# A change to a kernel

A Trainium2 kernel in raw Bass. Each change is traced through the code before it is run; then its result is given, and at the end why.

## The inputs

From the reference program:

~~~python
D_MODEL = 1024
BATCH = 1
SEQ = 1024
DEPTH = 2
GRID_W = 64
CTX_LEN = 256
EPS = 1e-6
Q_BLOCK = 128
ROPE_THETA = 10000.0
F32 = jnp.float32
POOL_WINDOWS = (2, 4, 8, 16)
POOL_GROUP = D_MODEL // 8
POOL_WIDTH = POOL_GROUP * len(POOL_WINDOWS)
DIFF_HEADS = 4
DIFF_HEAD_DIM = 64
DIFF_V_DIM = 2 * DIFF_HEAD_DIM
DIFF_QK_WIDTH = DIFF_HEADS * 2 * DIFF_HEAD_DIM
DIFF_WIDTH = DIFF_HEADS * DIFF_V_DIM
AB_IN_WIDTH = POOL_WIDTH + 2 * DIFF_QK_WIDTH + DIFF_WIDTH
AB_OUT_WIDTH = POOL_WIDTH + DIFF_WIDTH
MLA_HEADS = 16
MLA_NOPE = 64
MLA_ROPE = 32
MLA_QK = MLA_NOPE + MLA_ROPE
MLA_V = 64
MLA_Q_RANK = 384
MLA_KV_RANK = 256
FFN_HIDDEN = -(-(8 * D_MODEL) // (3 * 256)) * 256
N_AB = (DEPTH + 1) // 2
N_MLA = DEPTH // 2
kernel_name = "hybrid_pool_diffattn_mla_prefix_dit"
~~~

The reference program's inputs, by name, type and shape:

~~~text
x: float32 [1, 1024, 1024]
c: float32 [1, 1024]
ctx: float32 [1, 256, 1024]
c_ctx: float32 [1024]
mod_w: float32 [2, 1024, 6144]
mod_b: float32 [2, 6144]
norm_mix_g: float32 [2, 1024]
norm_ffn_g: float32 [2, 1024]
ffn_w_gate: float32 [2, 1024, 2816]
ffn_w_up: float32 [2, 1024, 2816]
ffn_w_down: float32 [2, 2816, 1024]
ab_w_in: float32 [1, 1024, 2048]
ab_w_out: float32 [1, 1024, 1024]
pool_w: float32 [1, 4, 128, 128]
pool_scale: float32 [1, 512]
diff_q_norm_g: float32 [1, 64]
diff_k_norm_g: float32 [1, 64]
diff_lam_q1: float32 [1, 64]
diff_lam_k1: float32 [1, 64]
diff_lam_q2: float32 [1, 64]
diff_lam_k2: float32 [1, 64]
diff_subln_g: float32 [1, 128]
mla_w_dq: float32 [1, 1024, 384]
mla_q_lat_g: float32 [1, 384]
mla_w_uq: float32 [1, 384, 1536]
mla_w_dkv: float32 [1, 1024, 288]
mla_kv_lat_g: float32 [1, 256]
mla_w_ukv: float32 [1, 256, 2048]
mla_q_norm_g: float32 [1, 96]
mla_k_norm_g: float32 [1, 96]
mla_w_out: float32 [1, 1024, 1024]
~~~

## The kernel

This version passes the check below. Parts that the changes do not touch are left out, as marked.

~~~python
from contextlib import ExitStack
import numpy as np
import concourse.bass as bass
from concourse import mybir
F32 = mybir.dt.float32
F32R = mybir.dt.float32r
ALU = mybir.AluOpType
ACT = mybir.ActivationFunctionType
AX = mybir.AxisListType
D = 1024
KT = D // 128
LAT, CTX = 1024, 256
# ... lines 13 to 20 left out
Q_RANK, KV_RANK = 384, 256
# ... lines 22 to 26 left out
BANK = 512
CHUNKS = ((0, 512), (512, 512), (1024, 256))
RANGES = ((0, LAT, 0), (LAT, T, 1))
TT = T // 128
QT = LAT // 128
VEC = {}
def _vec_columns():
    at = 0
# ... lines 35 to 76 left out
def load_block(e, sp, p, i, j, src):
    sp.wait_ge(e.split_done, p.number(i, j) + 1)
    s = p.slots[j]
    sp.dma_start(e.raw[:, s, 0:src.shape[1]], src).then_inc(e.raw_full[s], 16)
def settle_pool(e):
    e.nc.gpsimd.tensor_tensor(e.spare[:, 0:1], e.ident[:, 0:1], e.ident[:, 0:1], ALU.mult)
def split_block(e, pool, p, i, j, n):
# ... lines 84 to 87 left out
    nc.gpsimd.tensor_scalar(e.whi[:, s, 0:n], e.raw[:, s, 0:n], 1.0, 1.0, ALU.mult, ALU.mult).then_inc(e.split_hi, 1)
    pool.wait_ge(e.split_hi, num + 1)
    nc.gpsimd.tensor_tensor(e.wlo[:, s, 0:n], e.raw[:, s, 0:n], e.whi[:, s, 0:n].bitcast(F32),
# ... lines 91 to 100 left out
    at = 0
# ... lines 102 to 109 left out
def weight_pairs(e, s, m, acts, kt=KT):
    w = lambda buf, k: buf[:, s, k * m:(k + 1) * m]
    return [(w(e.whi, k), w(e.wlo, k), *acts(k)) for k in range(kt)]
def attention0(e, qs, ks, vs, P, p1, pt, o_sb, sq, tmp, ahi, alo, pooled, mixp, w_out):
    nc, S = e.nc, e.scratch
    N, PT, RING_P = 10 * HEADS0, 6, 6
    PAIR_COUNT, PERIODS = 5 * HEADS0, 10 * HEADS0 + 12
    first_unit = [sum(len(PAIRS0[y % 5]) for y in range(J)) for J in range(PAIR_COUNT + 1)]
    with ExitStack() as ctx:
# ... lines 119 to 126 left out
        M0, CB, M1, TB, OB = 0, 2 * BANK, 2 * BANK + 2 * CTX, 5 * BANK, 7 * BANK
# ... lines 128 to 164 left out
        def tbank(x):
            return TB + turn_index[x] % 2 * BANK
        def tiles(h, p):
            return 2 * p, 2 * p + 1
        with nc.Block() as block:
# ... lines 170 to 310 left out
            def _(act):
# ... lines 312 to 328 left out
                def copy(x):
# ... lines 330 to 336 left out
                    nc.scalar.activation(pt[:, u % PT, :], e.ps[:, tbank(x):tbank(x) + BANK], ACT.Copy).then_inc(s["copy"], 1)
                def copy_out(J):
# ... lines 339 to 342 left out
                    nc.scalar.activation(o_sb[:, h % 2, 256 * p:256 * p + 256], e.ps[:, OB:OB + 256], ACT.Copy).then_inc(s["out"], 1)
                def normed(h, p):
                    x = 5 * h + p
                    act.wait_ge(s["tmp"], x + 1)
                    nc.scalar.activation(ahi[:, h, 256 * p:256 * p + 256], tmp[:, x % 2, :], ACT.Copy).then_inc(s["nhi"], 1)
# ... lines 348 to 480 left out
    for at, a, n in POOL_SEGS:
        sp.dma_start(u[:, g, at:at + n], e.scratch["u0"][g, :, a:a + n]).then_inc(e.pool_in[g], 16)
def pool_mixer(e, ahi, alo, residual, x_dram, pooled, parts, weights):
# ... lines 484 to 487 left out
    with ExitStack() as ctx:
# ... lines 489 to 494 left out
        with nc.Block() as block:
# ... lines 496 to 568 left out
            def _(act):
                act.wait_ge(e.pool_w, 16)
                nc.scalar.activation(minus[:], pw[:], ACT.Copy, scale=-1.0).then_inc(s["minus"], 1)
                for g, w in enumerate(WINDOWS):
                    nc.scalar.activation(scaled[:, g, :], pw[:, g, :], ACT.Copy, scale=1.0 / w).then_inc(s["scaled"], 1)
                for g in range(G):
                    x = VEC["pool_scale"][0] + g
                    for c, (a, w) in enumerate(CHUNKS):
                        act.wait_ge(s["y"], 3 * g + c + 1)
                        nc.scalar.activation(ahi[:, g, a:a + w], e.ps[:, (g % 2) * 3 * BANK + a:(g % 2) * 3 * BANK + a + w],
                                             ACT.Copy, scale=e.vec[:, x:x + 1]).then_inc(s["hi"], 1)
def heads1(e, cqh, cql, ckh, ckl, krt, ssb, spare):
    nc, S = e.nc, e.scratch
    KQ, KK = Q_RANK // 128, KV_RANK // 128
    NQ = HEADS1 * QK1
    OUTS, VOUTS = 8, 4
# ... lines 585 to 588 left out
        at, taken = taken, taken + n
# ... lines 590 to 593 left out
    ssr, epsq, epsk, wc, sw, rc = view(TT), view(QT), view(TT), view(TT), view(TT), view(TT)
    ssq, ssk, sdq, sdk, rq = view(HEADS1), view(HEADS1), view(HEADS1), view(HEADS1), view(HEADS1)
    rk, rkr = view(2, HEADS1), view(2, HEADS1)
    at = (TT + 1) * ROPE
    krot = e.squares[:, at:at + TT * ROPE].rearrange("p (t f) -> p t f", f=ROPE)
    with ExitStack() as ctx:
        sb, sem = e.phase(ctx)
        kn, wqh = sb("h1_kn", [128, 4, NQ], F32), sb("h1_wqh", [128, 3, KQ, BANK], F32R)
        wkh, wkl = sb("h1_wkh", [128, 4, KK, BANK], F32R), sb("h1_wkl", [128, 4, KK, BANK], F32R)
        vout = sb("h1_vout", [128, VOUTS, BANK], F32)
        even = sb("h1_even", [QK1, OUTS // 2, BANK], F32)
        assert nc.sbuf_base <= e.ahead_at
        at = e.ahead_at + 16 * NQ
        qn = e.ahead
        wql = nc.alloc_sbuf_tensor_at("h1_wql", [128, 3, KQ, BANK], F32R, offset=at)
        odd = nc.alloc_sbuf_tensor_at("h1_odd", [QK1, OUTS // 2, BANK], F32, offset=at + 12 * KQ * BANK)
        at += 12 * KQ * BANK + 2 * OUTS * BANK
# ... lines 611 to 613 left out
        s = {x: sem("h1_" + x) for x in (
            "cons", "whi", "wlo", "tab", "pre", "sw", "rc", "prep", "unitq", "unitk", "unitv", "sqq", "sqk", "ssq", "ssk",
            "sdq", "sdk", "rq", "rk", "rkr", "qs", "ks", "ra", "qrot", "kr", "turn", "out0", "out1", "vout")}
        wfull = [sem(f"h1_wfull{x}") for x in range(7)]
        stored = [sem(f"h1_stored{x}") for x in range(OUTS)]
        vstored = [sem(f"h1_vstored{x}") for x in range(VOUTS)]
        QB, KB, VBANK, TB = 0, 3 * BANK, (5 * BANK, 2 * BANK), 6 * BANK
        WORDER = (("q", 0), ("k", 0), ("q", 1), ("k", 1), ("q", 2), ("k", 2), ("k", 3))
        def raw(x):
            kind, n = WORDER[x]
            rows = KQ if kind == "q" else KK
            return qn[:, x % 4, 0:rows * BANK].rearrange("p (k f) -> p k f", f=BANK)
        def weight(x, low):
            kind, n = WORDER[x]
            return ((wqh, wql), (wkh, wkl))[kind == "k"][low][:, n, :, :]
        def split_at(kind, n):
            return WORDER.index((kind, n)) + 1
# ... lines 631 to 641 left out
        def turn_bank(n):
            if WIDE <= n < WIDE + 8 or n >= LAST:
                return (TB, TB + BANK, QB, QB + BANK)[(n - WIDE) % 4]
            return TB + n % 2 * BANK
        def store(n):
            which, g = turn_source(n)
            u8 = n % 8
            to = S[which + "1"][2 * u8:2 * u8 + 2, :, 256 * g:256 * g + 256].rearrange("h d t -> d h t")
# ... lines 650 to 655 stand in the diff
            @block.sync
            def _(sp):
                sp.dma_start(tk, e.dram["rope_tab"]).then_inc(s["cons"], 16)
                sp.dma_start(gr, e.dram["rope_g"]).then_inc(s["cons"], 16)
                for x, (kind, n) in enumerate(WORDER):
# ... lines 661 to 667 stand in the diff
                def store_turn(t, u):
                    n = turn_number(t, u)
                    if n is None:
# ... lines 671 to 675 left out
                def store_v(t, half):
                    n = 2 * t + half
                    sp.wait_ge(s["vout"], n + 1)
                    sp.dma_start(S["v1"][t, :, half * BANK:(half + 1) * BANK], vout[:, n % VOUTS, :]).then_inc(vstored[n % VOUTS], 16)
# ... lines 680 to 695 left out
                e.stored, e.vstored = [(x, 16 * (TURNS // OUTS)) for x in stored], [(x, 16 * (2 * TT // VOUTS)) for x in vstored]
# ... lines 697 to 738 left out
            def _(pe):
                def project(out, t, ch, cl, wh, wl, n, kt):
                    a = slice(t * 128, (t + 1) * 128)
# ... lines 742 to 748 stand in the diff
                        pe.wait_ge(s["vout"], 2 * t)
# ... lines 750 to 756 stand in the diff
                        pe.wait_ge(s["out0"], WIDE // 2 + 4)
                        pe.wait_ge(s["out1"], WIDE // 2 + 4)
                    at = key_bank(t) + n * BANK
# ... lines 760 to 773 stand in the diff
                        return
                    which, g = turn_source(n)
                    src = (qn, kn)[which == "k"]
                    if n % 8 == 0:
# ... lines 778 to 791 left out
                filler(e, pe, VBANK[0], 4)
# ... lines 793 to 814 left out
                        turn(t, u)
                pe.wait_ge(s["vout"], 2 * TT)
                filler(e, pe, VBANK[0], 3)
            @block.scalar
# ... lines 819 to 824 stand in the diff
                    if n is None or n % 2:
                        return
                    which, g = turn_source(n)
                    act.wait_ge(s["turn"], n + 1)
                    if n >= OUTS:
                        act.wait_ge(stored[n % OUTS], 16 * (n // OUTS))
                    nc.scalar.activation(turned(n), e.ps[0:QK1, turn_bank(n):turn_bank(n) + BANK],
                                         ACT.Copy, scale=(qg, kg)[which == "k"][:, 0:1]).then_inc(s["out0"], 1)
# ... lines 833 to 848 left out
                def root_q(t):
# ... lines 850 to 852 left out
                    nc.scalar.activation(sdq, ssq, ACT.Sqrt, bias=epsq[:, t:t + 1], scale=1.0 / QK1).then_inc(s["sdq"], 1)
                def root_k(t):
                    act.wait_ge(s["ssk"], t + 1)
                    if t:
                        act.wait_ge(s["rk"], t)
                    nc.scalar.activation(sdk, ssk, ACT.Sqrt, bias=epsk[:, t:t + 1], scale=1.0 / QK1).then_inc(s["sdk"], 1)
                def value_out(t, n):
                    u = 2 * t + n
# ... lines 861 to 867 stand in the diff
                act.wait_ge(s["pre"], 5)
                nc.scalar.activation(sw, wc, ACT.Sqrt).then_inc(s["sw"], 1)
                act.wait_ge(s["rc"], 1)
                for t in range(TT - 1):
# ... lines 872 to 895 left out
                    out(TT - 1, u)
                for t in (TT, TT + 1):
                    for u in range(8):
                        out(t, u)
# ... lines 900 to 906 stand in the diff
                    if n is None or n % 2 == 0:
                        return
                    which, g = turn_source(n)
                    dve.wait_ge(s["turn"], n + 1)
# ... lines 911 to 942 left out
                def scale_k(t):
# ... lines 944 to 951 left out
                        dve.wait_ge(s["turn"], 16 * (t // 2) - 16)
                    nc.vector.tensor_tensor(kn[:, t % 4, :].rearrange("p (h d) -> p h d", d=QK1)[:, :, 0:NOPE],
                                            e.ps[:, key_bank(t):key_bank(t) + 2 * BANK].rearrange("p (h d) -> p h d", d=NOPE),
# ... lines 955 to 960 stand in the diff
                nc.vector.tensor_scalar(epsq, ssb[:, 16:16 + QT], 1.0 / Q_RANK, EPS, ALU.mult, ALU.add).then_inc(s["pre"], 1)
                nc.vector.tensor_tensor(krb_sq(krt, sq), krt, krt, ALU.mult).then_inc(s["pre"], 1)
                dve.wait_ge(s["pre"], 5)
# ... lines 964 to 966 left out
                nc.vector.tensor_reduce(ssr, krb_sq(krt, sq), AX.X, ALU.add).then_inc(s["pre"], 1)
                dve.wait_ge(s["pre"], 9)
                nc.vector.tensor_scalar(ssr, ssr, 1.0 / QK1, EPS, ALU.mult, ALU.add).then_inc(s["pre"], 1)
# ... lines 970 to 976 stand in the diff
                for t in range(TT - 1):
                    out(t, 0)
                    if t:
# ... lines 980 to 1006 left out
    for name, at, n, done in (("k1", 0, T, e.stage_k), ("q1", T, LAT, e.stage_q)):
        sp.dma_start(e.stage[0:QK1, at:at + n], e.scratch[name][bass.ds(h, 1), :, :].rearrange("o p t -> p (o t)")).then_inc(done, 16)
def attention1(e, oh, ol, residual, mixp, w_out, ring_at):
    nc, S = e.nc, e.scratch
    with ExitStack() as ctx:
# ... lines 1012 to 1015 left out
        p = sb("a1_p", [128, 2, LAT], F32)
        ph, pl = sb("a1_ph", [128, 2, LAT], F32R), sb("a1_pl", [128, 2, LAT], F32R)
        raw, rec, whole = sb("a1_raw", [128, LAT], F32), sb("a1_recip", [64, LAT], F32), sb("a1_whole", [128, LAT], F32)
# ... lines 1019 to 1022 left out
        s = {x: sem("a1_" + x) for x in ("begun", "unit", "zero", "qkhi", "qkact", "qklo", "vhi", "vlo", "v0", "v1", "rows", "aux", "auxr", "neg", "st", "exp", "pl",
                                         "pv", "raw", "sums", "cols", "row", "rec", "last", "whole", "ohi", "out", "x")}
        OB, XB = 4 * BANK, 6 * BANK
        KS, MAXES = TT, 20
# ... lines 1027 to 1041 left out
        def walk(eng, step):
            def head(h, par, tiles, more=True):
                for kk in range(KS):
# ... lines 1045 to 1050 left out
        with nc.Block() as block:
            @block.sync
            def _(sp):
                free_at_start(sp, [(s["auxr"], 2), (s["exp"], 8), (s["pv"], 2), (s["raw"], 1),
# ... lines 1055 to 1059 left out
                def values(h, par, first=False):
                    if not first:
                        sp.wait_ge(s["pv"], h * KS - KS + 2)
                    sp.dma_start(whole_values(par), S["v1"][:, :, bass.ds(h * VD1, VD1)].rearrange("t p v -> p t v")).then_inc(s[f"v{par}"], 16)
                def reciprocals(g):
                    sp.wait_ge(s["raw"], g + 2)
                    sp.dma_start(sums[:, :], raw[64:65, :].rearrange("o (p x) -> o p x", p=128)).then_inc(s["sums"], 16)
# ... lines 1067 to 1086 left out
                sp.wait_ge(s["st"], 2 * KS * HEADS1)
# ... lines 1088 to 1092 left out
            def _(pe):
# ... lines 1094 to 1127 left out
                def scores(h, par, kk, x):
                    k, a = h * KS + kk, x * BANK
# ... lines 1130 to 1137 left out
                def value(h, par, kk, x):
                    k, a = h * KS + kk, x * BANK
                    if kk == 0 and x == 0:
                        pe.wait_ge(s["vlo"], h + 1)
                        pe.wait_ge(s["raw"], h + 1)
# ... lines 1143 to 1146 left out
                    nc.tensor.matmul(e.ps[:, o:o + BANK], vone, h_, start=kk == 0, stop=False)
                    nc.tensor.matmul(e.ps[0:VD1, o:o + BANK], vl, h_, start=False, stop=False)
                    last = nc.tensor.matmul(e.ps[:, o:o + BANK], vone, l_, start=False, stop=kk == KS - 1)
                    if x == 1:
# ... lines 1151 to 1156 stand in the diff
                        elif more:
                            scores(h + 1, 1 - par, 0, x)
                        for u in units[x:x + 1]:
# ... lines 1160 to 1166 left out
                for u in range(AUX):
                    if u == MAXES:
                        filler(e, pe, 0, 2)
                    aux(0, 0, u, True)
# ... lines 1171 to 1177 stand in the diff
                filler(e, pe, XB, 13)
            def place(buf, par, tile):
                return buf[64 * par:64 * par + 64, bass.ds(tile, 1), 0:LAT].rearrange("p o t -> p (o t)")
            @block.vector
            def _(dve):
# ... lines 1183 to 1220 left out
                def values_low(g, par):
                    dve.wait_ge(s["vhi"], g + 1)
                    nc.vector.tensor_tensor(low_values(par), whole_values(par), high_values(par).bitcast(F32), ALU.subtract)\
                      .then_inc(s["vlo"], 1)
                def high_parts(h, g, par):
                    if not isinstance(h, int) or h:
                        dve.wait_ge(s["st"], h * 2 * KS)
# ... lines 1228 to 1244 left out
                def recip_last(g, x):
                    if x == 0:
                        dve.wait_ge(s["raw"], g + 2)
                        dve.wait_ge(s["whole"], g + 1)
                    nc.vector.reciprocal(rec[:, x * 128:(x + 1) * 128], raw[64:128, x * 128:(x + 1) * 128]).then_inc(s["last"], 1)
                def divide(g, par):
                    dve.wait_ge(s["out"], g + 1)
                    nc.vector.tensor_tensor(whole[64 * par:64 * par + 64, :], raw[0:64, :], rec[:, :],
# ... lines 1253 to 1268 left out
            def _(act):
                def step(h, par, tiles, kk, more):
                    k = h * KS + kk
# ... lines 1272 to 1289 left out
                def queries_high(g, par):
                    act.wait_ge(e.stage_q, g * 16 + 16)
                    nc.scalar.activation(qs[0:QK1, par, 0, BANK:LAT], whole_queries(BANK, LAT), ACT.Copy).then_inc(s["qkact"], 1)
                def keys_high(g, par):
                    act.wait_ge(e.stage_k, g * 16 + 16)
                    nc.scalar.activation(ks[0:QK1, par, 0, LAT:T], whole_keys(LAT, T), ACT.Copy).then_inc(s["qkact"], 1)
                def values_high(g, par):
                    act.wait_ge(s[f"v{par}"], (g - par) * 8 + 16)
                    nc.scalar.activation(high_values(par), whole_values(par), ACT.Copy).then_inc(s["vhi"], 1)
                def copy_out(g):
                    act.wait_ge(s["pv"], g * KS + KS + 2)
                    act.wait_ge(s["whole"], g + 1)
                    nc.scalar.activation(raw[:, :], e.ps[:, OB:OB + LAT], ACT.Copy).then_inc(s["raw"], 1)
                def high(g, par, tile):
                    act.wait_ge(s["whole"], g + 2)
                    nc.scalar.activation(place(oh, par, tile), whole[64 * par:64 * par + 64, :], ACT.Copy).then_inc(s["ohi"], 1)
# ... lines 1306 to 1308 left out
                nc.scalar.activation(ks[0:QK1, 0, 0, 0:LAT], whole_keys(0, LAT), ACT.Copy).then_inc(s["qkhi"], 1)
                act.wait_ge(e.stage_q, 16)
                nc.scalar.activation(qs[0:QK1, 0, 0, 0:BANK], whole_queries(0, BANK), ACT.Copy).then_inc(s["qkhi"], 1)
# ... lines 1312 to 1318 left out
            def _(pool):
                def step(h, par, tiles, kk, more):
                    k = h * KS + kk
# ... lines 1322 to 1324 left out
                        nc.gpsimd.tensor_tensor(pl[:, kk % 2, c], p[:, kk % 2, c], ph[:, kk % 2, c].bitcast(F32),
                                                ALU.subtract).then_inc(s["pl"], 1)
                for x, n in e.stored:
                    pool.wait_ge(x, n)
# ... lines 1329 to 1335 stand in the diff
                    nc.gpsimd.tensor_scalar(vs[:, par, :, VD1:2 * VD1], e.sel[:, 2:2 + VD1].rearrange("p (o v) -> p o v", o=1)
                                            .broadcast_to([128, TT, VD1]), 1.0, 1.0, ALU.mult, ALU.mult).then_inc(s["rows"], 1)
                    pool.wait_ge(s["rows"], 4 * par + 4)
                pool.wait_ge(s["qkhi"], 2)
                pool.wait_ge(s["qkact"], 2)
# ... lines 1341 to 1348 stand in the diff
def krb_sq(krt, sq):
    return sq[:, 0:TT * ROPE].rearrange("p (t f) -> p t f", f=ROPE)
def partial(nc, out, pairs, k0, k1):
    n = len(pairs)
# ... lines 1353 to 1357 left out
def mixer_ffn(e, name, stream, h, hi, lo, n_tok, w_out, w_ffn, layer, hidden, latents=None, out=None, mixp=None, split=0):
# ... lines 1359 to 1362 left out
    which = 2 * layer + 1
# ... lines 1364 to 1377 left out
    with ExitStack() as ctx:
# ... lines 1379 to 1390 left out
        else:
# ... lines 1392 to 1401 left out
            wh, wl = (w[:].rearrange("p s (h f) -> p (s h) f", f=BANK) for w in (e.whi, e.wlo))
# ... lines 1403 to 1413 left out
        if latents:
# ... lines 1415 to 1417 left out
            cqh, cql, ckh, ckl, krt, ssb = latents
# ... lines 1419 to 1424 left out
            TB = 6 * BANK
# ... lines 1426 to 1480 left out
        with nc.Block() as block:
            @block.sync
            def _(sp):
# ... lines 1484 to 1503 left out
                def load_pair(i, j, old, wait, p=mid):
# ... lines 1505 to 1508 left out
                    sp.dma_start(e.raw[:, sl, :], source).then_inc(e.raw_full[sl], 16)
# ... lines 1510 to 1544 left out
            def _(pool):
# ... lines 1546 to 1551 left out
                for N in range(2 * KT):
                    if N >= split:
# ... lines 1554 to 1588 left out
                def weight_half(j, c, p=mid):
                    return e.raw[:, p.slots[j], c * BANK:(c + 1) * BANK]
# ... lines 1591 to 1664 left out
            def _(pe):
# ... lines 1666 to 1720 left out
                def down(p, i, j, pair, between=None):
# ... lines 1722 to 1724 left out
                    for x, parts in enumerate(uses if between is None else last_uses):
                        pe.wait_ge(s["out"], pair * NB + x + 1)
                        for m, a, w, at in parts:
                            o = (6 + x % 2) * BANK + at
                            last = products(nc, e.ps[:, o:o + w],
                                            [(e.whi[:, y, m * 128:(m + 1) * 128], e.wlo[:, y, m * 128:(m + 1) * 128],
# ... lines 1731 to 1825 left out
                def turn(c):
# ... lines 1827 to 1830 left out
                    for y in range(w // 128):
                        last = nc.tensor.transpose(e.ps[:, TB + y * 128:TB + (y + 1) * 128],
# ... lines 1833 to 1865 left out
            def _(act):
# ... lines 1867 to 1878 left out
                def root(d, x, tail):
                    y = part_tiles(x)
                    act.wait_ge(d["sum"], x + 1)
                    nc.scalar.activation(rms[:, y[0]:y[-1] + 1], e.ps[:, sums_at(tail) + y[0]:sums_at(tail) + y[-1] + 1], ACT.Sqrt,
                                         bias=e.eps[:, 0:1], scale=1.0 / D).then_inc(d["rms"], 1)
# ... lines 1884 to 1924 left out
                def tile(p, i, jg, at, y, between=()):
# ... lines 1926 to 1934 left out
                    for c, (a, w) in enumerate(chunks):
# ... lines 1936 to 1938 left out
                        nc.scalar.activation(hh[:, y, a:a + w], hm[:, a:a + w], ACT.Copy).then_inc(s["hi"], 1)
# ... lines 1940 to 1943 left out
                def factor_high(dst, of, done_):
                    nc.scalar.activation(dst, of, ACT.Copy).then_inc(s[done_], 1)
                def first_part(i, idx):
                    act.wait_ge(s["product"], i * PRODUCTS + idx + 1)
                    nc.scalar.activation(part_at[0], e.ps[:, pbank[idx]:pbank[idx] + BANK], ACT.Copy).then_inc(s["first"], 1)
# ... lines 1949 to 1954 left out
                def up_pair(i):
# ... lines 1956 to 1958 left out
                    for x, (f, c) in enumerate(QUARTERS):
                        act.wait_ge(s["uprod"], i * 4 + 4 + x + 1)
                        nc.scalar.activation(hh[:, f, c * BANK:(c + 1) * BANK], quarter[f, c], ACT.Copy).then_inc(s["hi"], 1)
# ... lines 1962 to 2004 left out
                def evict(x):
# ... lines 2006 to 2009 left out
                    if j == KR:
                        act.wait_ge(t["add"], c + 1)
                        nc.scalar.activation(part[:, a:a + w], o, ACT.Copy).then_inc(t["kr"], 1)
# ... lines 2013 to 2022 left out
                    d = ckh[:, j, a:a + w] if j < KV else cqh[:, j - Q0, a:a + w]
                    nc.scalar.activation(d, o, ACT.Copy, scale=e.vec[:, lgain[j]:lgain[j] + 1]).then_inc(t["hi"], 1)
# ... lines 2025 to 2043 left out
            def _(dve):
# ... lines 2045 to 2084 left out
                    nc.vector.tensor_tensor(total[:, a:a + w], total[:, a:a + w], sq[:, x % 2, 0:w], ALU.add).then_inc(s["add"], 1)
# ... lines 2086 to 2284 left out
                def turned(c):
                    a, w = CHUNKS[c]
                    dve.wait_ge(t["turn"], c + 1)
                    src = e.ps[:, TB:TB + w].rearrange("p (t f) -> p t f", f=128)
                    nc.vector.tensor_copy(krt[:, a // 128:(a + w) // 128, :], src[:, :, 0:ROPE]).then_inc(t["krt"], 1)
                def evict(x):
# ... lines 2291 to 2295 left out
                    dh, dl = ((p[:, j, a:a + w] if j < KV else q[:, j - Q0, a:a + w]) for p, q in ((ckh, cqh), (ckl, cql)))
# ... lines 2297 to 2302 left out
                        nc.vector.tensor_tensor(tot[:, a:a + w], tot[:, a:a + w], part[:, a:a + w], ALU.add).then_inc(t["add"], 1)
# ... lines 2304 to 2322 left out
def layer0_rest(e, stream, h, hi, lo, w_out, w_ffn, latents, mixp, slots_at, hi_at, gated, split):
# ... lines 2324 to 2337 left out
    CB = 6 * pairs
# ... lines 2339 to 2351 left out
    with ExitStack() as ctx:
# ... lines 2353 to 2376 left out
        wh, wl = (w[:].rearrange("p s (h f) -> p (s h) f", f=BANK) for w in (e.whi, e.wlo))
# ... lines 2378 to 2393 left out
        cqh, cql, ckh, ckl, krt, ssb = latents
# ... lines 2395 to 2399 left out
        TB = 6 * BANK
# ... lines 2401 to 2469 left out
        with nc.Block() as block:
            @block.sync
            def _(sp):
# ... lines 2473 to 2475 left out
                def ctx_load(q):
# ... lines 2477 to 2482 left out
                    sp.dma_start(e.raw[:, p.slots[j], :], tile(at)).then_inc(e.raw_full[p.slots[j]], 16)
                def load(p, j, at):
                    sp.dma_start(e.raw[:, p.slots[j], :], tile(at)).then_inc(e.raw_full[p.slots[j]], 16)
# ... lines 2486 to 2533 left out
            def _(pool):
# ... lines 2535 to 2545 left out
                for N in range(split, 2 * KT):
# ... lines 2547 to 2611 left out
                def weight_half(j, c, p):
                    return e.raw[:, p.slots[j], c * BANK:(c + 1) * BANK]
# ... lines 2614 to 2684 left out
            def _(pe):
# ... lines 2686 to 2735 left out
                def ctx_down(q, sl, p, c, begins, ends):
                    pe.wait_ge(s["clo"], q + 1)
                    pe.wait_ge(s["chlo"], p * 2 + 2)
                    for x in range(2):
                        o, tok = ctx_out(x, c), slice(x * 128, x * 128 + 128)
                        for z in range(2):
                            w = slice(z * BANK, z * BANK + BANK)
                            for n, (a, b) in enumerate(((chh, e.whi), (chh, e.wlo), (chl, e.whi))):
# ... lines 2744 to 2864 left out
                def turn(c):
# ... lines 2866 to 2869 left out
                    for z in range(w // 128):
                        last = nc.tensor.transpose(e.ps[:, TB + z * 128:TB + (z + 1) * 128],
                                                   part[:, a + z * 128:a + (z + 1) * 128], e.ident[:])
                    last.then_inc(t["turn"], 1)
                for x, (j, c) in enumerate(ljobs):
# ... lines 2875 to 2882 left out
                    if x == 0:
                        piece(latp, j, c, lbank(x), done, 0, 1, True)
                        filler(e, pe, TB, 3)
# ... lines 2886 to 2901 left out
            def _(act):
                def root(d, x, tail):
                    z = part_tiles(x, tail)
                    act.wait_ge(d["sum"], x + 1)
                    nc.scalar.activation(rms[:, z[0]:z[-1] + 1], e.ps[:, sums_at(tail) + z[0]:sums_at(tail) + z[-1] + 1], ACT.Sqrt,
                                         bias=e.eps[:, 0:1], scale=1.0 / D).then_inc(d["rms"], 1)
# ... lines 2908 to 2942 left out
                def ctx_high(q):
# ... lines 2944 to 2947 left out
                    nc.scalar.activation(e.whi[:, ctx_slot(q), :], e.raw[:, ctx_slot(q), :], ACT.Copy).then_inc(s["chi"], 1)
# ... lines 2949 to 2954 left out
                def ctx_hidden(t_):
# ... lines 2956 to 2959 left out
                    nc.scalar.activation(chh[:, t_ % 2, :], chm[:, z:z + CTX], ACT.Copy).then_inc(s["chid"], 1)
# ... lines 2961 to 2995 left out
                def factor_high(dst, of, done_):
                    nc.scalar.activation(dst, of, ACT.Copy).then_inc(s[done_], 1)
                def row_sum(n):
                    act.wait_ge(s["shared"], n + 1)
                    shared_load(n + 2)
                    nc.scalar.activation(sq[:, :], sq[:, :], ACT.Copy, accum_out=e.mod[:, 16 + OWN + SHARED + n, 0:1]).then_inc(s["summed"], 1)
# ... lines 3002 to 3035 left out
                def evict_down(c):
                    act.wait_ge(s["cuse"], CB - 1 + c)
                    nc.scalar.activation(hole(plain, 1, c), two(ctx_out(1, c)), ACT.Copy).then_inc(s["cev1"], 1)
# ... lines 3039 to 3052 left out
                def first_part(i, idx):
                    act.wait_ge(s["product"], i * PRODUCTS + idx + 1)
                    nc.scalar.activation(part_at[0], e.ps[:, pbank[idx]:pbank[idx] + BANK], ACT.Copy).then_inc(s["first"], 1)
                def iteration(i):
# ... lines 3057 to 3064 left out
                    for x, (f, c) in enumerate(QUARTERS):
                        act.wait_ge(s["uprod"], i * 4 + 4 + x + 1)
                        nc.scalar.activation(hole(hi, f, c), quarter[f, c], ACT.Copy).then_inc(s["hi"], 1)
# ... lines 3068 to 3092 left out
                def evict(x):
# ... lines 3094 to 3097 left out
                    if j == KR:
                        act.wait_ge(t["add"], c + 1)
                        nc.scalar.activation(part[:, a:a + w], o, ACT.Copy).then_inc(t["kr"], 1)
# ... lines 3101 to 3110 left out
                    d = ckh[:, j, a:a + w] if j < KV else cqh[:, j - Q0, a:a + w]
                    nc.scalar.activation(d, o, ACT.Copy, scale=e.vec[:, lgain[j]:lgain[j] + 1]).then_inc(t["hi"], 1)
# ... lines 3113 to 3116 left out
                for x in range(16):
# ... lines 3118 to 3120 left out
                    if x == 3:
                        act.wait_ge(e.raw_full[0], latp.filled(0, 0))
                        act.wait_ge(s["product"], pairs * PRODUCTS)
                        nc.scalar.activation(e.whi[:, 0, :], e.raw[:, 0, :], ACT.Copy).then_inc(e.split_hi, 1)
# ... lines 3125 to 3142 left out
            def _(dve):
# ... lines 3144 to 3189 left out
                def ctx_low(q):
# ... lines 3191 to 3194 left out
                    nc.vector.tensor_tensor(e.wlo[:, z, :], e.raw[:, z, :], e.whi[:, z, :].bitcast(F32), ALU.subtract).then_inc(s["clo"], 1)
# ... lines 3196 to 3382 left out
                for x, of in enumerate(last_uses):
                    latent_use(pairs, x, of)
                    if x == 5:
                        dve.wait_ge(e.split_hi, latp.number(0, 0) + 1)
                        nc.vector.tensor_tensor(e.wlo[:, 0, :], e.raw[:, 0, :], e.whi[:, 0, :].bitcast(F32), ALU.subtract)\
# ... lines 3388 to 3406 left out
                def turned(c):
                    a, w = CHUNKS[c]
                    dve.wait_ge(t["turn"], c + 1)
                    src = e.ps[:, TB:TB + w].rearrange("p (t f) -> p t f", f=128)
                    nc.vector.tensor_copy(krt[:, a // 128:(a + w) // 128, :], src[:, :, 0:ROPE]).then_inc(t["krt"], 1)
                def evict(x):
# ... lines 3413 to 3417 left out
                    dh, dl = ((p[:, j, a:a + w] if j < KV else q[:, j - Q0, a:a + w]) for p, q in ((ckh, cqh), (ckl, cql)))
# ... lines 3419 to 3424 left out
                        nc.vector.tensor_tensor(tot[:, a:a + w], tot[:, a:a + w], part[:, a:a + w], ALU.add).then_inc(t["add"], 1)
# ... lines 3426 to 3445 left out
def matvec(e, dve, out, rows, cond, junk, done, at):
    for c in range(2):
        if at is not None:
            dve.wait_ge(done, at + c)
        e.nc.vector.scalar_tensor_tensor(junk, rows, 1.0, cond[c], ALU.mult, ALU.mult, accum_out=out[:, c:c + 1]).then_inc(done, 1)
def front(e, hi, lo, x, qs, ks):
    nc, S = e.nc, e.scratch
    V, K, Q, U = V0, K0, Q0_, U0
    PEMODS, FIRST, MODS, LATER, RAW = 8, 8, 16, 24, 2
    H = HEADS0
    with ExitStack() as ctx:
        sb, sem = e.phase(ctx)
        base = -(-nc.sbuf_base // 32) * 32
        whi, wlo = sb("f_whi", [128, 8, 1024], F32R), sb("f_wlo", [128, 8, 1024], F32R)
        mraw = [nc.alloc_sbuf_tensor_at(f"f_mraw{y}", [128, 4, 1024], F32, offset=base + y * 32768 + 16384) for y in range(2)]
        raw = sb("f_raw", [128, RAW, 1024], F32)
# ... lines 3462 to 3466 left out
        at = -(-nc.sbuf_base // 32) * 32
# ... lines 3468 to 3481 left out
        names = ("gains", "silu", "lamp", "lams", "lame", "lamd", "mraw", "mused", "mods", "modb", "whi", "wlo", "vdone",
# ... lines 3483 to 3533 left out
        with nc.Block() as block:
            @block.sync
            def _(sp):
                def weights(N):
                    if N >= RAW:
                        sp.wait_ge(s["wlo"], N - RAW + 1)
                    sp.dma_start(raw[:, N % RAW, :], e.dram["w_in"][N, :, :]).then_inc(wfull[N % RAW], 16)
# ... lines 3541 to 3588 left out
                for i, (p, t) in enumerate(SEQ0):
# ... lines 3590 to 3600 left out
                    if (p, t) == (U, 7):
                        sp.wait_ge(s["wlo"], 16)
# ... lines 3603 to 3616 left out
            def _(pool):
                def split(N):
                    pool.wait_ge(s["whi"], N + 1)
                    nc.gpsimd.tensor_tensor(wlo[:, wslot(N), :], raw[:, N % RAW, :], whi[:, wslot(N), :].bitcast(F32), ALU.subtract)\
                      .then_inc(s["wlo"], 1)
# ... lines 3622 to 3649 left out
                for N in range(3):
                    split(N)
                low(1)
                low(3)
                split(3)
                low(5)
                low(7)
                split(4)
                for k in range(1, KT):
# ... lines 3659 to 3662 left out
                    if k == 3:
                        split(5)
                split(6)
                split(7)
# ... lines 3667 to 3678 left out
                split(8)
                split(9)
                rope(6)
                split(10)
                rope(7)
                split(11)
                rope(8)
                rope(9)
                split(12)
                table(0)
                for g in range(10, 20):
                    rope(g)
                    if g in (11, 13, 16):
                        split(13 + (11, 13, 16).index(g))
            @block.tensor
            def _(pe):
# ... lines 3695 to 3712 left out
                def tile(p, t, between=None):
# ... lines 3714 to 3716 left out
                    for k in range(KT):
                        w = [buf[:, wslot(4 * p + k // 2), k % 2 * BANK:k % 2 * BANK + BANK] for buf in (whi, wlo)]
                        pr.append((hi[:, k, a], lo[:, k, a], *w))
                    for k in range(KT):
# ... lines 3721 to 3723 left out
                        if t == 0 and k % 2 == 0:
                            pe.wait_ge(s["wlo"], 4 * p + k // 2 + 1)
# ... lines 3726 to 3741 left out
                def unit(i):
                    h, c = divmod(i, 3)
                    a, w = CHUNKS[c]
                    if c == 0:
                        pe.wait_ge(s["wlo"], 12 + h + 1)
                    z = wslot(12 + h)
                    last = products(nc, e.ps[:, bank(U, i):bank(U, i) + w],
                                    [(whi[:, z, k * 128:(k + 1) * 128], wlo[:, z, k * 128:(k + 1) * 128],
# ... lines 3750 to 3773 left out
            def _(act):
                def whigh(N):
# ... lines 3776 to 3782 left out
                    nc.scalar.activation(whi[:, wslot(N), :], raw[:, N % RAW, :], ACT.Copy).then_inc(s["whi"], 1)
# ... lines 3784 to 3786 left out
                def root(c):
                    y = part_tiles(c)
                    act.wait_ge(s["sum"], 3 if c else 1)
                    nc.scalar.activation(rms[:, y[0]:y[-1] + 1], e.ps[:, ST + y[0]:ST + y[-1] + 1], ACT.Sqrt,
                                         bias=e.eps[:, 0:1], scale=1.0 / D).then_inc(s["rms"], 1)
# ... lines 3792 to 3810 left out
                def value_out(t):
# ... lines 3812 to 3815 left out
                    nc.scalar.activation(oh[:, o % FOUTS, :].bitcast(F32), e.ps[:, bank(V, t):bank(V, t) + BANK], ACT.Copy).then_inc(s["vcopy"], 1)
# ... lines 3817 to 3825 left out
                def group_root(g):
# ... lines 3827 to 3829 left out
                    nc.scalar.activation(sd, ss, ACT.Sqrt, bias=e.eps[:, 0:1], scale=1.0 / HD0).then_inc(s["root"], 1)
                def turn_high(n):
# ... lines 3832 to 3836 left out
                    nc.scalar.activation(oh[:, o % FOUTS, :], e.ps[:, b:b + BANK], ACT.Copy).then_inc(s["hi"], 1)
                def unit(i):
# ... lines 3839 to 3845 left out
                    nc.scalar.activation(tmp[:, i % 4, 0:w], e.ps[:, bank(U, i):bank(U, i) + w], ACT.Copy).then_inc(s["ut"], 1)
# ... lines 3847 to 4054 left out
def _walk0():
# ... lines 4056 to 4060 left out
    turns, outs, rows = {}, [], {}
    g = 0
    for i, (p, t) in enumerate(seq):
# ... lines 4064 to 4072 left out
        if (p == K0 and t >= 2) or p == Q0_ or (p == U0 and t < 6):
            rows[i] = 8 + len(rows)
    return seq, turns, outs, rows
SEQ0, TURNS0, OUTS0, ROWS0 = _walk0()
PAIRS0 = [[(2 * k, 2 * k + 1) for k in range(5)] if p < 4 else [(8, 9)] for p in range(5)]
def load_keys0(e, sp, kt, h, done, maps=(0, 1)):
# ... lines 4079 to 4083 left out
def load_queries0(e, sp, qt, h, done, maps=(0, 1)):
# ... lines 4085 to 4087 left out
def program(nc, dram, out):
# ... lines 4089 to 4091 left out
    with top:
# ... lines 4093 to 4100 left out
        e.ps = top.enter_context(nc.psum_tensor("ps", [128, 8 * BANK], F32))
# ... lines 4102 to 4116 left out
        def rings(ctx, slots=4, width=1024, split=True):
            new = e.sbuf(ctx)
            e.ahead_at = -(-nc.sbuf_base // 32) * 32 + 4 * AHEAD
            e.raw = new(f"raw{stream.n}", [128, slots, width], F32)
            if split:
                e.whi = new(f"whi{stream.n}", [128, slots, width], F32R)
                e.wlo = new(f"wlo{stream.n}", [128, slots, width], F32R)
# ... lines 4124 to 4146 left out
        at, size = nc.sbuf_top, 4 * LAT * Q_RANK // 128
# ... lines 4148 to 4152 left out
        with ExitStack() as c:
            hid = e.sbuf(c)("hidden0", [128, 4, T], F32R)
            with ExitStack() as c2:
# ... lines 4156 to 4163 left out
                e.raw = at_left("l0_raw", ring_at, [128, RING, 1024], F32)
                e.whi = at_left("l0_whi", ring_at + RING * 4096, [128, RING, 1024], F32R)
                e.wlo = at_left("l0_wlo", ring_at + 2 * RING * 4096, [128, RING, 1024], F32R)
# ... lines 4167 to 4180 left out
                ckh, ckl = hid[:, 0:2, :], hid[:, 2:4, :]
# ... lines 4182 to 4186 left out
                layer0_rest(e, stream, h, hi, lo, dram["w_out0"], dram["w_ffn"][0], (cqh, cql, ckh, ckl, krt, ssb), mixp, slots_at, left + 20480,
                            (gated[:, 0, :], gated[:, 1, :]), 1)
            heads1(e, cqh, cql, ckh, ckl, krt, ssb, spare)
        late.close()
        h = sb("residual1", [128, KT, LAT], F32)
        with ExitStack() as c:
# ... lines 4193 to 4198 left out
            mixer_ffn(e, "l1", stream, h, hi, lo, LAT, dram["w_out1"], dram["w_ffn"][1], 1,
                      (gated[:, 0, :], gated[:, 1, :], hid[:, 0:2, :], hid[:, 2:4, :]), out=out, mixp=mixp, split=RING)
# ... lines 4201 to 4296 left out
~~~

## The check

Each version is built for the chip and then run in the instruction-level simulator with its race detector on. The run must end, and the outputs must be finite and agree with the reference within bounds. A version can fail by a data race, a semaphore race, a deadlock, NaN or inf, wrong values, a read of memory that it has not written, or a refusal by the build. The simulator fills memory that was never written with NaN and refuses most reads of bytes that still belong to an earlier tile.

## Change 1, to the kernel above

~~~diff
--- before.py
+++ after.py
@@ -650,6 +650,8 @@
             return to, turned(n).rearrange("p (h t) -> p h t", h=2)
         def key_bank(t):
             return QB if t == TT - 1 else KB
+        def value_bank(t, n):
+            return TB if (t, n) == (0, 1) else VBANK[n]
         def turn_before(n):
             return max((m for m in range(n) if turn_bank(m) == turn_bank(n)), default=None)
         with nc.Block() as block:
@@ -661,7 +663,7 @@
                     if x < 2:
                         continue
                     if x >= 4:
-                        sp.wait_ge(s["wlo"], x - 3)
+                        sp.wait_ge(s["wlo"], x - 3 + KQ - 1)
                     src = e.dram["w_uq" if kind == "q" else "w_ukv"]
                     sp.dma_start(raw(x), src[n, :, :, :]).then_inc(wfull[x], 16)
                 e.clear_old(sp)
@@ -742,7 +744,7 @@
                     return products(nc, out, [(ch[:, k, a], cl[:, k, a], wh[:, n, k, :], wl[:, n, k, :]) for k in range(kt)])
                 def query(t, n):
                     if t == 0:
-                        pe.wait_ge(s["wlo"], split_at("q", n))
+                        pe.wait_ge(s["wlo"], split_at("q", n) + KQ - 1)
                     elif n == 0:
                         pe.wait_ge(s["qs"], 2 * t)
                     if t and n == 2:
@@ -750,7 +752,7 @@
                     project(e.ps[:, QB + n * BANK:QB + (n + 1) * BANK], t, cqh, cql, wqh, wql, n, KQ).then_inc(s["unitq"], 1)
                 def key(t, n):
                     if t == 0:
-                        pe.wait_ge(s["wlo"], split_at("k", n))
+                        pe.wait_ge(s["wlo"], split_at("k", n) + KQ - 1)
                     elif n == 0 and t < TT - 1:
                         pe.wait_ge(s["ks"], t)
                     elif n == 0:
@@ -760,14 +762,15 @@
                     project(e.ps[:, at:at + BANK], t, ckh, ckl, wkh, wkl, n, KK).then_inc(s["unitk"], 1)
                 def value(t, n):
                     if t == 0:
-                        pe.wait_ge(s["wlo"], split_at("k", 2 + n))
+                        pe.wait_ge(s["wlo"], split_at("k", 2 + n) + KQ - 1)
                     if n == 0 and t:
                         pe.wait_ge(s["vout"], 2 * t - 1)
-                    if n == 1:
+                    if n == 1 and t:
                         pe.wait_ge(s["qs"], 2 * t + 1 if t < QT else 2 * QT)
                         if t >= QT:
                             pe.wait_ge(s["vout"], 2 * t)
-                    project(e.ps[:, VBANK[n]:VBANK[n] + BANK], t, ckh, ckl, wkh, wkl, 2 + n, KK).then_inc(s["unitv"], 1)
+                    at = value_bank(t, n)
+                    project(e.ps[:, at:at + BANK], t, ckh, ckl, wkh, wkl, 2 + n, KK).then_inc(s["unitv"], 1)
                 def turn(t, u):
                     n = turn_number(t, u)
                     if n is None:
@@ -819,6 +822,10 @@
             def _(act):
                 def split(x):
                     act.wait_ge(e.pre_w[x] if x < 2 else wfull[x], 16)
+                    if x == 0:
+                        for k in range(KQ):
+                            nc.scalar.activation(weight(0, 0)[:, k, :], raw(0)[:, k, :], ACT.Copy).then_inc(s["whi"], 1)
+                        return
                     nc.scalar.activation(weight(x, 0), raw(x), ACT.Copy).then_inc(s["whi"], 1)
                 def out(t, u):
                     n = turn_number(t, u)
@@ -861,7 +868,7 @@
                     act.wait_ge(s["unitv"], u + 1)
                     if u >= VOUTS:
                         act.wait_ge(vstored[u % VOUTS], 16 * (u // VOUTS))
-                    nc.scalar.activation(vout[:, u % VOUTS, :], e.ps[:, VBANK[n]:VBANK[n] + BANK], ACT.Copy, scale=rc[:, t:t + 1])\
+                    nc.scalar.activation(vout[:, u % VOUTS, :], e.ps[:, value_bank(t, n):value_bank(t, n) + BANK], ACT.Copy, scale=rc[:, t:t + 1])\
                       .then_inc(s["vout"], 1)
                 for x in range(7):
                     split(x)
@@ -900,7 +907,13 @@
             @block.vector
             def _(dve):
                 def split(x):
-                    dve.wait_ge(s["whi"], x + 1)
+                    if x == 0:
+                        for k in range(KQ):
+                            dve.wait_ge(s["whi"], k + 1)
+                            nc.vector.tensor_tensor(weight(0, 1)[:, k, :], raw(0)[:, k, :], weight(0, 0)[:, k, :].bitcast(F32), ALU.subtract)\
+                              .then_inc(s["wlo"], 1)
+                        return
+                    dve.wait_ge(s["whi"], x + KQ)
                     nc.vector.tensor_tensor(weight(x, 1), raw(x), weight(x, 0).bitcast(F32), ALU.subtract).then_inc(s["wlo"], 1)
                 def out(t, u):
                     n = turn_number(t, u)
@@ -955,6 +968,8 @@
                                             rk[:, t % 2, :].rearrange("p (h o) -> p h o", o=1).broadcast_to([128, HEADS1, NOPE]),
                                             ALU.mult).then_inc(s["ks"], 1)
                 a, b = VEC["k_g1"]
+                split(0)
+                split(1)
                 nc.vector.memset(qg[:], 1.0).then_inc(s["pre"], 1)
                 nc.vector.memset(kg[:], 1.0).then_inc(s["pre"], 1)
                 nc.vector.tensor_scalar(wc, ssb[:, 0:TT], 1.0 / KV_RANK, EPS, ALU.mult, ALU.add).then_inc(s["pre"], 1)
@@ -970,7 +985,7 @@
                 dve.wait_ge(s["pre"], 10)
                 nc.vector.tensor_tensor(epsk, ssr, wc, ALU.mult).then_inc(s["pre"], 1)
                 dve.wait_ge(s["pre"], 11)
-                for x in range(7):
+                for x in range(2, 7):
                     split(x)
                 dve.wait_ge(s["sw"], 1)
                 nc.vector.reciprocal(rc, sw).then_inc(s["rc"], 1)
@@ -1151,6 +1166,8 @@
                         last.then_inc(s["pv"], 1)
                 def step(h, par, tiles, kk, more):
                     units = list(UNITS.get(kk, ())) if more else []
+                    if isinstance(h, int) and h == 0 and kk == KS - 1:
+                        pe.wait_ge(s["rows"], 8)
                     for x in range(2):
                         if kk < KS - 1:
                             scores(h, par, kk + 1, x)
@@ -1171,7 +1188,7 @@
                     if u < MAXES:
                         filler(e, pe, 0, 1, CTX)
                 filler(e, pe, 0, 1)
-                pe.wait_ge(s["rows"], 8)
+                pe.wait_ge(s["rows"], 4)
                 for x in range(2):
                     scores(0, 0, 0, x)
                 walk(pe, step)
@@ -1329,7 +1346,7 @@
                 zeros = p[:].rearrange("p x t -> p (x t)")[QK1:QK1 + 1, :]
                 nc.gpsimd.memset(zeros, 0.0).then_inc(s["zero"], 1)
                 pool.wait_ge(s["zero"], 1)
-                for par in range(2):
+                def rows(par):
                     for dst, one in ((ks[QK1:QK1 + 1, par, 0, :], 1.0), (ks[QK1:QK1 + 1, par, 1, :], 0.0), (qs[QK1:QK1 + 1, par, 1, :], 0.0)):
                         nc.gpsimd.tensor_scalar(dst, zeros[:, 0:dst.shape[1]], one, 1.0, ALU.add, ALU.mult).then_inc(s["rows"], 1)
                     pool.wait_ge(s["rows"], 4 * par + 3)
@@ -1341,8 +1358,11 @@
                 for whole, hi, lo in ((whole_keys(0, T), ks[0:QK1, 0, 0, :], ks[0:QK1, 0, 1, :]),
                                       (whole_queries(0, LAT), qs[0:QK1, 0, 0, :], qs[0:QK1, 0, 1, :])):
                     nc.gpsimd.tensor_tensor(lo, whole, hi.bitcast(F32), ALU.subtract).then_inc(s["qklo"], 1)
+                rows(0)
                 pool.wait_ge(s["vhi"], 1)
                 nc.gpsimd.tensor_tensor(low_values(0), whole_values(0), high_values(0).bitcast(F32), ALU.subtract).then_inc(s["vlo"], 1)
+                pool.wait_ge(s["vlo"], 1)
+                rows(1)
                 walk(pool, step)
                 for N in range(RING):
                     split_block(e, pool, mixp, 0, N, 1024)
~~~

### Trace

1. The hunks in order.
 - heads1: new `value_bank(t, n)`, which gives TB for (0, 1) and `VBANK[n]` otherwise.
 - sync: the raw reload waits for `wlo` at `x - 3 + KQ - 1`.
 - PE `query`, `key`, `value`: `wlo` thresholds grow by KQ - 1 = 2. `value(0, 1)` loses its `qs` wait and writes bank 6.
 - ACT `split(0)`: three copies and three `whi` increments. `value_out` reads `value_bank`.
 - DVE `split(0)`: three subtractions, with `x + KQ` as the wait for the others. Splits 0 and 1 move ahead of the `pre` work, and the later loop is `range(2, 7)`.
 - attention1 PE: the start waits for `rows` 4 instead of 8. A wait for 8 appears in `step` at h = 0, kk = KS - 1.
 - attention1 Pool: the loop over `par` becomes `rows(par)`. `rows(0)` runs after the `qklo` operations, and `rows(1)` after `vlo` reaches 1.

2. `whi` counts. ACT gives 1, 2, 3 for x = 0, 4 for x = 1, and 9 for x = 6. DVE x = 0 waits for 1, 2, 3. x = 1 waits for 1 + 3 = 4, x = 3 for 6, and x = 6 for 9. Each equals the count after the matching copy, so these agree.

3. `wlo` counts. After split x the count is x + 3. `query(0,0)` waits for 1 + 2 = 3. `key(0,0)` has WORDER index 1, so it waits for 2 + 2 = 4. `query(0,2)` has index 4 and waits for 7. `value(0,1)` uses ("k", 3), index 6, and waits for 9. All are exact.
 The reload at x = 4 into raw slot 0 waits for 4 - 3 + 2 = 3, meaning all three subtractions of split 0. Each of these followed its ACT copy through `whi`, so both readers of slot 0 are covered. x = 6 waits for 5, meaning split 2. Nothing is one short.

4. Can moving splits 0 and 1 form a cycle? ACT copies 0 and 1 wait only on `e.pre_w[0]` and `e.pre_w[1]`; sync skips x < 2, so those loads are issued elsewhere. The DVE `pre` work still gives five increments before `dve.wait_ge(s["pre"], 5)`, and ACT's wait for `pre` 5 still follows its seven splits.
 ACT copy 6 needs the load behind `wlo` 5, which is DVE split 2. That split comes after the `pre` chain, as it did before. The printed `pre` waits are met by DVE's own increments; lines 964 to 966 are left out. No printed wait closes a loop.

5. Operands. `weight(0, 0)[:, k, :]` is [128, 512] F32R in SBUF, and `raw(0)[:, k, :]` is F32 of the same shape. The subtraction reads two SBUF tensors on all partitions, both starting at partition 0. These are legal for ACT and DVE.

6. Does bank 6 have another user when `value(0, 1)` writes it? Banks 0 to 2 hold queries, 3 and 4 keys, 5 holds value half 0, and 6 and 7 hold turns. The matching read is ACT's `value_out(0, 1)`, at the same `value_bank`, after `unitv` 2.
 The first later writer is turn 0. `query(1, 2)` contains `pe.wait_ge(s["vout"], 2 * t)`, that is `vout` 2, so any PE instruction after it is ordered behind that read. `turn_number` is left out. However, a store covers 256 tokens (two tiles), and `out` continues through t = TT and TT + 1, which points to turns lagging two tiles. Turn 0 then falls after `query(1, 2)`.
 The dropped `qs` wait protected bank 2, which `value(0, 1)` no longer touches. `query(1, *)` still starts with `qs` 2.

7. Pool order in attention1 is now: memset `zeros`; wait `zero` 1; wait `qkhi` 2 and `qkact` 2; two `qklo` operations; `rows(0)`, giving `rows` 1 to 4; wait `vhi` 1; `vlo`; wait `vlo` 1; `rows(1)`, giving 5 to 8; `walk`. Inside `rows(1)` the printed waits are for `rows` 7 and 8, both met by Pool's own increments. The counts are consistent.

8. Who needs the par = 1 rows? `scores(h + 1, 1 - par, 0, x)` at kk = KS - 1 reads `ks`/`qs` of par 1 including row QK1 = 96. The new `pe.wait_ge(s["rows"], 8)` stands before the x loop there, for the integer head 0. The values of par 0 need `vs[:, 0, :, VD1:2 * VD1]`, written by increment 4. The destinations are covered.

9. What does `rows(1)` read? `zeros = p[:].rearrange("p x t -> p (x t)")[QK1:QK1 + 1, :]`, so the source is partition 96 of `p`, the [128, 2, LAT] buffer. The key destinations have T = 1280 columns, so `zeros[:, 0:1280]` spans all of p slot 0 (columns 0 to 1023) and the first 256 columns of slot 1. The query destination reads columns 0 to 1023. `p` is no private constant: Pool's walk computes `pl[:, kk % 2, c]` from `p[:, kk % 2, c]` minus `ph`, so on every key tile all 128 partitions hold probabilities. Slot 0 is filled at kk = 0.

10. Is that first filling ordered behind `rows(1)`? The exponential needs scores (0, 0). Formerly PE issued those after `rows` 8, when both passes over `zeros` had completed, which protected the source as well as the destinations. Now PE passes at `rows` 4, emits `scores(0, 0, 0, 0)` and `(…, 1)`, and the exponential of tile 0 may write p slot 0.
 At `rows` 4 Pool still has `wait vhi 1`, a full `low_values(0)` subtraction, `wait vlo 1`, and only then the reads by `rows(1)`. PE's `value` waits for `vlo` 1, but `step` issues scores before values, and `vlo` 1 precedes `rows(1)` anyway. The new wait for 8 lies at kk = KS - 1 = 9, after many exponentials. Slot 1 is exposed likewise, since scores for kk = 1 need only PE progress.

11. Could ACT itself be held? Its step body, lines 1272 to 1289, is left out, so a wait there on `rows` cannot be excluded. But the change adds none to ACT, and the old code had PE's wait for 8 in front. A wait on `pl` for reusing a p slot could not concern the first two fills. `vhi` runs from ACT to Pool and gives no order back. Engines are independent and ordered only by semaphores, as the Trainium skill's architecture page "Trainium Architecture — The Big Picture" says. The read of partition 96 and the exponential's write of it are therefore unordered on everything printed.

12. Consequence beyond the race: if the exponential wins, rows 96 of `ks` and `qs` for par 1 receive probabilities plus 1 or 0, which would give finite wrong values. The conflicting access comes before that.

13. Weighing. The heads1 half holds, with bank 6 reuse as its riskiest point, closed by `vout` 2 at `query(1, 2)`. In attention1, lowering PE's first wait to 4 releases ACT's writes into `p` while `rows(1)` still has to read zeros from it. That conflict should be met first, as an SBUF data race early in attention1. Wrong values are the second possibility, and a pass remains only if an unseen ACT wait covers it.

Verdict before the run: it fails with a data race (chance of passing: 7 in 100).

### Result

The version failed with a data race.

~~~text
RaceCondition: Single-core race (core 0)
WRITE(a1_p) without proper synchronization with prior op READ(a1_p) which is Pool instruction #1210, but this WRITE is only synchronized with Pool instructions through #1207.
Prior Instruction I-16077 :  PL TensorScalarPtr out=[dt.float32r@a1_k_13559_set+495360:[[5120, 1], [1, 1280]]] in=[dt.float32@a1_p_set+196608:[[2048, 1], [1, 1280]], 0, 1] op0=AluOpType.add reverse0=False op1=AluOpType.mult reverse1=False apply_transpose=False is_tensor_scalar_addr=False is_scalar_tensor_tensor=False is_tensor_tensor_scan=False negate_second_output=False  update:S[a1_rows]++1
Current Instruction I-15527 : ACT Activation out=[dt.float32@a1_p_set:[[2048, 128], [1, 512]]] in=[dt.float32@ps_set:[[4096, 128], [1, 512]], 0, 1, 0] func=ActivationFunctionType.Exp  update:S[a1_exp]++1
~~~

## Trying a fix

Steps 9 and 10 found this: Pool #1210 is the second key-row write of `rows(1)` (`a1_k` offset 495360), reading `a1_p` from 196608, partition 96; the `Exp` write has order only through #1207. The later fill needs a zero source outside `p`.

~~~diff
--- before.py
+++ after.py
@@ -1349,5 +1349,7 @@
                 def rows(par):
                     for dst, one in ((ks[QK1:QK1 + 1, par, 0, :], 1.0), (ks[QK1:QK1 + 1, par, 1, :], 0.0), (qs[QK1:QK1 + 1, par, 1, :], 0.0)):
-                        nc.gpsimd.tensor_scalar(dst, zeros[:, 0:dst.shape[1]], one, 1.0, ALU.add, ALU.mult).then_inc(s["rows"], 1)
+                        n = dst.shape[1]
+                        blank = ks[QK1:QK1 + 1, 0, 1, 0:n].bitcast(F32) if par else zeros[:, 0:n]
+                        nc.gpsimd.tensor_scalar(dst, blank, one, 1.0, ALU.add, ALU.mult).then_inc(s["rows"], 1)
                     pool.wait_ge(s["rows"], 4 * par + 3)
                     nc.gpsimd.tensor_scalar(vs[:, par, :, VD1:2 * VD1], e.sel[:, 2:2 + VD1].rearrange("p (o v) -> p o v", o=1)
~~~

`rows(1)` now reads the zero row of `ks`, plane 1 of par 0, complete by the wait for `rows` 3; printed head copies write only partitions 0 to 95. The `p` reads of `rows(0)` precede PE's wait for 4. Counts and space stay unchanged. Remaining risks are a left-out writer of that `ks` row, the float32r bitcast, or a second fault hidden later in attention1; none looks likely. Chance of passing: 85 in 100.

The patched version passed the check.

The pass confirms that the par 1 fill no longer needs `p`; the patched version was not run on a chip. The patch cures the fault and gives up nothing of the change: `rows(1)` still follows `vlo` and PE still starts at `rows` 4. That `ks` row 96 keeps its zeros was a guess at left-out lines. The source is not the only possible place: the `zeros` reads of par 1 could instead precede the increment that releases PE, with the counts adjusted.

## Why change 1 failed

The deciding rule, that engines are ordered only by semaphores, is in the Trainium skill's architecture page. In the kernel before the change, the reads of `zeros` for both parities were protected by PE's wait for `rows` 8 before `scores(0, 0, 0, x)`. A chip could put exponentials into row 96 of parity 1; not run.

The trace in hindsight. Step 10 decided it, after step 9 found that `zeros` lies in `p`. The counts of steps 2, 3 and 7 hold.

The result settles step 11's doubt about the omitted ACT lines: nothing there held the Exp. Step 6 rested on the omitted `turn_number` ("points to turns lagging two tiles"). The patched version keeps the bank 6 change and passes, which supports that reading in the simulator only. It also keeps PE's first wait at `rows` 4 and the later wait for 8, so the destinations of step 8 are covered there too. Step 12's wrong values were not run; the patched version no longer has their cause.

To carry over. When a start wait is lowered because later initialisation can be delayed, check what that initialisation reads as well as what it writes: a constant kept in a borrowed working buffer must be read before the buffer's first real writer is released, or be taken from another place that keeps its value.
